# A change to a kernel

A Trainium2 kernel in raw Bass. Each change is traced through the code before it is run; then its result is given, and at the end why.

## The inputs

From the reference program:

~~~python
D_MODEL = 1024
BATCH = 1
SEQ = 1024
DEPTH = 1
DEC_BATCH = 8
DEC_SEQ = 8
PAST_LEN = 1024
PAGE_SIZE = 128
D_ATTN = D_MODEL // 2
D_SSM = D_MODEL - D_ATTN
H_A = 4
DV = D_ATTN // H_A
DQK = DV // 2
Q_BLOCK = 128
SSM_CH = 16
SSM_GROUPS = D_SSM // SSM_CH
SSM_P = 64
PEER_HEADS = 8
PEER_KEYS = 128
PEER_EXPERTS = PEER_KEYS * PEER_KEYS
PEER_TOPK = 16
PEER_DKEY = 256
PEER_DHALF = PEER_DKEY // 2
PEER_BLOCK = 128
ALPHA = (2.0 * DEPTH) ** 0.25
BETA = (8.0 * DEPTH) ** -0.25
EPS = 1e-5
MASK_VALUE = -1e30
kernel_name = "hymba_diffattn_s5_peer_step"
~~~

The reference program's inputs, by name, type and shape:

~~~text
x_prompt: float32 [1, 1024, 1024]
x_sample: float32 [8, 8, 1024]
cache_k: float32 [1, 80, 128, 4, 2, 64]
cache_v: float32 [1, 80, 128, 4, 128]
state_ssm_re: float32 [1, 8, 32, 64]
state_ssm_im: float32 [1, 8, 32, 64]
page_table: int32 [8, 8]
w_in: float32 [1, 1024, 2048]
lambda_q1: float32 [1, 64]
lambda_k1: float32 [1, 64]
lambda_q2: float32 [1, 64]
lambda_k2: float32 [1, 64]
attn_subln_g: float32 [1, 128]
ssm_lambda_re: float32 [1, 32, 64]
ssm_lambda_im: float32 [1, 32, 64]
ssm_log_dt: float32 [1, 32]
ssm_b_re: float32 [1, 32, 64, 16]
ssm_b_im: float32 [1, 32, 64, 16]
ssm_c_re: float32 [1, 32, 16, 64]
ssm_c_im: float32 [1, 32, 16, 64]
ssm_d: float32 [1, 32, 16]
ssm_w_glu: float32 [1, 512, 512]
ssm_b_glu: float32 [1, 512]
w_out: float32 [1, 1024, 1024]
ln1_g: float32 [1, 1024]
ln1_b: float32 [1, 1024]
peer_w_q: float32 [1, 1024, 2048]
peer_q_g: float32 [1, 256]
peer_sub_keys: float32 [1, 8, 2, 128, 128]
peer_u: float32 [1, 16384, 1024]
peer_v: float32 [1, 16384, 1024]
ln2_g: float32 [1, 1024]
ln2_b: float32 [1, 1024]
~~~

## The kernel

This version passes the check below. Parts that the changes do not touch are left out, as marked.

~~~python
import math
from contextlib import ExitStack
import numpy as np
import concourse.bass as bass
from concourse import mybir
from concourse.alu_op_type import AluOpType as ALU
F32 = mybir.dt.float32
I32 = mybir.dt.int32
U32 = mybir.dt.uint32
ACT = mybir.ActivationFunctionType
X = mybir.AxisListType.X
P = 128
DM = 1024
KC = DM // P
SEQ = 1024
NT = SEQ // P
DB, DS = 8, 8
SR = DB * DS
TR = SEQ + SR
DA = 512
H = 4
DQ = 64
DV = 128
G, C, SP_ = 32, 16, 64
GP = G // 2
L = 8
NCH = SEQ // L
NC = NCH + DB
PAST = 1024
PG = 8
EH = 8
TOP = 16
NK = EH * TOP
NKEY = 128
EPS = 1e-5
ALPHA = 2.0 ** 0.25
LAM_INIT = 0.8 - 0.6 * math.exp(0.0)
SLOPE = [2.0 ** (-8.0 * (h + 1) / H) for h in range(H)]
QSCALE = [DQ ** -0.5 / s for s in SLOPE]
MASKED = -1e34
LOW = -3.0e38
WB = SEQ - P
RING = 6
# ... lines 44 to 46 left out
MAGIC = 12582912.0
class Steps:
    def __init__(self, eng, sem):
        self.eng, self.sem, self.n = eng, sem, 0
    def __call__(self, ins):
        self.n += 1
        ins.then_inc(self.sem, 1)
        self.eng.wait_ge(self.sem, self.n)
    def restart(self):
        self.eng.sem_clear(self.sem)
        self.n = 0
def build(nc, a, o):
    top = ExitStack()
    with top:
        def alloc(ctx):
            def sb(name, shape, dt=F32):
                return ctx.enter_context(nc.sbuf_tensor(name, shape, dt))
            return sb
        sems = {}
        def sem(name):
            if name not in sems:
                sems[name] = top.enter_context(nc.semaphore(name))
            return sems[name]
        sb = alloc(top)
        ident = sb("ident", [P, P])
# ... lines 72 to 74 left out
        psum = top.enter_context(nc.psum_tensor("psum", [P, 8, 512], F32))
        bank = [psum[:, i, :] for i in range(8)]
        scr_q = nc.dram_tensor("scr_q", (P, H, TR), F32, kind="Internal").ap()
        scr_s = nc.dram_tensor("scr_s", (P, H, TR), F32, kind="Internal").ap()
        scr_u = nc.dram_tensor("scr_u", (G, C, L, NC), F32, kind="Internal").ap()
        scr_y = nc.dram_tensor("scr_y", (G, C, L, NC), F32, kind="Internal").ap()
        startup(nc, a, o, alloc, sem, ident, kT, vrows, neglam, bank, scr_q, scr_u, scr_y, scr_s)
        trunk(nc, a, o, alloc, sem, ident, kT, vrows, neglam, bank, psum, scr_q, scr_s)
def startup(nc, a, o, alloc, sem, ident, kT, vrows, neglam, bank, scr_q, scr_u, scr_y, scr_s):
    with ExitStack() as ctx:
# ... lines 85 to 100 left out
        BB = sb("BB", [P, 2, GP, C])
        bigA = sb("bigA", [P, G * P])
        bigB = sb("bigB", [P, 2 * GP * NC])
        CP = sb("CP", [P, 2, GP, L + 1, C])
        EX = sb("EX", [P, 2, GP, NCH])
# ... lines 106 to 108 left out
        BP = bigA[:, :].rearrange("p (n i j c) -> p n i j c", n=2, i=GP, j=L)
        T = bigA[:, :].rearrange("p (g c) -> p g c", g=G)
        W = bigB[:, 0:2 * GP * P].rearrange("p (i n c) -> p i n c", i=GP, n=2)
        HP = bigB[:, :].rearrange("p (n i c) -> p n i c", n=2, i=GP)
        K0 = tAB[0:C, :, :].rearrange("c a b -> c (a b)").rearrange("c (g m d) -> c g m d", g=G, m=L)
        V = kT[:, :, :].rearrange("p h t -> p (h t)").rearrange("p (n i c) -> p n i c", n=2, i=GP)
        U = vrows[:, :, :].rearrange("p t n -> p (t n)")[:, 0:G * NC].rearrange("p (g n) -> p g n", g=G)
# ... lines 116 to 125 left out
        CHUNK = [(0, 384), (384, 384), (768, TR - 768)]
        BLOCKS = [6, 7, 0, 1, 2, 3, 4, 5]
        U0, Q0, K_0, G0, V_0 = 0, 12, 24, 42, 62
        def rows_of(t):
            return P if t < NT else SR
        def glu_block(b):
            return (32 * b, 32) if b < 4 else (NCH, DB)
        def w_slot(i):
            return w[:, i % 3, :, :], f"w_in{i % 3}", 16 * (i // 3 + 1)
        with nc.Block() as block:
            @block.sync
            def _(sp):
                def w_load(i):
                    if i >= 3:
                        sp.wait_ge(sem("w_done"), i - 2)
                    sp.dma_start(w[:, i % 3, :, :], a["w_in"][BLOCKS[i]]).then_inc(sem(f"w_in{i % 3}"), 16)
                def x_load(c):
                    t0, n = CHUNK[c]
                    sp.dma_start(xT[:, :, t0:t0 + n], a["x_T"][:, :, t0:t0 + n]).then_inc(sem(f"xT_in{c}"), 16)
                def k_out(n):
                    blk, t = divmod(n, NT + 1)
                    rows = rows_of(t)
                    dst = k_rows[t * P:t * P + P, :] if t < NT else ks_rows
                    sp.wait_ge(sem("k_row"), n + 1)
                    sp.dma_start(dst[:, 256 * blk:256 * blk + 256], krow[:rows, n % 3, :]).then_inc(sem(f"k_out{n % 3}"), 16)
                def v_out(n):
                    blk, t = divmod(n, NT + 1)
                    rows = rows_of(t)
                    dst = v_rows[t * P:t * P + P, :] if t < NT else vs_rows
                    sp.wait_ge(sem("v_row"), n + 1)
                    sp.dma_start(dst[:, 256 * blk:256 * blk + 256], vrows[:rows, t, 256 * blk:256 * blk + 256])\
                      .then_inc(sem("v_out"), 16)
# ... lines 158 to 225 left out
            @block.gpsimd
            def _(pool):
                pool.memset(ident[:, :], 0.0).then_inc(sem("id0"), 1)
                pool.wait_ge(sem("id0"), 1)
                pool.affine_select(out=ident[:, :], in_=ident[:, :], compare_op=ALU.not_equal, fill=1.0,
                                   base=0, pattern=[[-1, P]], channel_multiplier=1).then_inc(sem("ident"), 1)
                pool.wait_ge(sem("ss_Wps"), 8)
                pool.memset(T, 0.0).then_inc(sem("T_zero"), 1)
            @block.tensor
            def _(pe):
                def ring(n):
                    if n >= 4:
                        pe.wait_ge(sem("z_ev"), n - 3)
                    return bank[n % 4]
                def columns(n, i, q, c):
                    slot, name, value = w_slot(i)
                    t0, cols = CHUNK[c]
                    pe.wait_ge(sem(name), value)
                    pe.wait_ge(sem(f"xT_in{c}"), 16)
                    out = ring(n)
                    for k in range(KC):
                        last = pe.matmul(out[:, 0:cols], slot[:, k, P * (q % 2):P * (q % 2) + P], xT[:, k, t0:t0 + cols],
                                         start=k == 0, stop=k == KC - 1)
                    last.then_inc(sem("z_ps"), 1)
                def rows(n, i, t):
                    slot, name, value = w_slot(i)
                    pe.wait_ge(sem(name), value)
                    r = rows_of(t)
                    out = ring(n)
                    for k in range(KC):
                        last = pe.matmul(out[:r, 0:256], xT[:, k, t * P:t * P + r], slot[:, k, :], start=k == 0, stop=k == KC - 1)
                    last.then_inc(sem("z_ps"), 1)
                def k_columns(n):
                    r = rows_of(n % (NT + 1))
                    pe.wait_ge(sem("k_row"), n + 1)
                    if n < 2:
                        pe.wait_ge(sem("ss_y"), GP // 3 + 1)
                    else:
                        pe.wait_ge(sem("k_Tcopied"), n - 1)
                    for c in range(2):
                        last = pe.transpose(bank[4 + n % 2][:, c * P:c * P + r], krow[:r, n % 3, c * P:(c + 1) * P], ident[:r, :r])
                    last.then_inc(sem("k_T"), 1)
# ... lines 268 to 353 left out
            def _(act):
# ... lines 355 to 368 left out
                def evict(n, u, scale):
# ... lines 370 to 374 left out
                    if u < 12:
                        ins = act.activation(st[:, u % 3, 0:cols].rearrange("p (j n) -> p j n", j=L),
                                             bank[n % 4][:, 0:cols].rearrange("p (n j) -> p j n", j=L), ACT.Copy)
                    else:
                        ins = act.activation(st[:, u % 3, 0:cols], bank[n % 4][:, 0:cols], ACT.Copy, scale=scale)
                    ins.then_inc(sem("z_ev"), 1)
# ... lines 381 to 431 left out
            def _(dve):
                step = Steps(dve, sem("dve_step"))
                tt, ts = dve.tensor_tensor, dve.tensor_scalar
                def cmul(ore, oim, ar, ai, br, bi, shape, neg_im=False):
# ... lines 436 to 445 left out
                    if neg_im:
                        step(tt(t1, t1, t2, ALU.add))
                        step(ts(oim, t1, -1.0, None, ALU.mult))
                    else:
                        step(tt(oim, t1, t2, ALU.add))
                dve.wait_ge(sem("lam_in"), 16)
# ... lines 452 to 587 left out
                u2 = B[:, 1, :, :].rearrange("p i c -> p (i c)")[:, 0:P].rearrange("p (b i) -> p b i", b=DB)
                for q, (x0, x1, op) in enumerate(((h0r, h0i, ALU.subtract), (h0i, h0r, ALU.add))):
                    tt(u1, x0, p8[0], ALU.mult)
                    step(tt(u2, x1, p8[1], ALU.mult))
                    step(tt(u1, u1, u2, op))
                    step(tt(tB[:, q * P:(q + 1) * P].rearrange("p (b i) -> p b i", b=DB), u1,
# ... lines 594 to 615 left out
                       .then_inc(sem("gl_mul"), 1)
def trunk(nc, a, o, alloc, sem, ident, kT, vrows, neglam, bank, psum, scr_q, scr_s):
    with ExitStack() as ctx:
        sb = alloc(ctx)
        w_out = sb("w_out_sb", [P, KC, DM])
        keysT = sb("keysT", [P, 2 * EH, NKEY])
        wq = sb("wq", [P, 2, KC, 2 * NKEY])
        lng = sb("lng", [P, 4, DM])
        subg = sb("subg", [P, DV])
        gk = sb("gk", [P, 2])
        bias = sb("bias", [P, SEQ + DS])
        qT = sb("qT", [P, H, P])
        oT = qT
        sT = sb("sT_t", [P, 4, P])
        E = sb("E", [P, 2 * SEQ])
        aT = sb("aT", [P, KC, P])
        x1 = sb("x1", [P, 2, DM])
        junk = sb("junk", [P, DM], mybir.dt.bfloat16)
        UV = sb("UV", [P, RING, 2 * DM])
        D = sb("D", [P, RING, SR])
        id2 = sb("id2", [P, SR])
        small = sb("small", [P, 64])
        bn = sb("bn", [P, 2, 6])
        mv = sb("mv", [P, 2])
        bn2 = sb("bn2", [P, 2, 6])
        mv2 = sb("mv2", [P, 2])
        qh = sb("qh", [P, 2 * NKEY])
        qTh = sb("qTh", [P, 2, P])
        sc = sb("sc", [P, 2, 2 * NKEY])
        sc2 = sb("sc2", [P, 2 * NKEY])
        cand = sb("cand", [P, TOP * TOP])
        vt = sb("vt", [P, 2 * EH, TOP])
        it = sb("it", [P, 2 * EH, TOP], U32)
        itf = sb("itf", [P, 2 * EH, TOP])
        best = sb("best", [P, EH, TOP])
        pos = sb("pos", [P, EH, TOP], U32)
        pf = sb("pf", [P, NK])
        key = sb("key", [P, NK])
        gcur = sb("gcur", [P, 2, NK])
        icur = sb("icur", [P, 2, NK], U32)
        iot_i = sc2[:, 0:TOP].bitcast(I32)
        iot = sb("iot", [P, TOP])
        acts = sb("acts", [P, RING])
        ge = sb("ge", [P, RING])
        wge = sb("wge", [P, RING])
        qbd = sb("qbd", [P, H, 64])
        vnew = sc[0:DS, :, :].rearrange("p a b -> p (a b)")
        PTn = sb("PTn", [DS, 64])
        sel = sb("sel", [64, P])
        rowc = sb("rowc", [64, 8])
        headm = sb("headm", [64, H])
        wm = sb("wm", [64, DS])
        rowi = sb("rowi", [64, 2], I32)
        pages = sb("pages", [1, DB * PG], I32)
        Kst = wq[:, :, :, :].rearrange("p s k n -> p s (k n)").rearrange("p s (g n) -> p s g n", n=DA)
        Ef = E[:, :]
        def S2(c, nk):
            return psum[:, 2 * c:2 * c + 2, :].rearrange("p b n -> p (b n)")[:, 0:nk]
        y_prompt = o[0].rearrange("b t d -> (b t) d")
        y_sample = o[1].rearrange("b t d -> (b t) d")
        ku = a["cache_k"].rearrange("d g t h c q -> (d g) t (h c q)")
        vu = a["cache_v"].rearrange("d g t h v -> (d g) t (h v)")
        table = a["peer_uv"]
        def wait(eng, name, value):
            if value > 0:
                eng.wait_ge(sem(name), value)
        def steps(t):
            return NK if t < NT else NK // 2
        def rows_of(t):
            return P if t < NT else SR
        def number(t, k):
            return NK * t + k
        def order(t):
            return range(EH) if t < NT else (0, 4, 1, 5, 2, 6, 3, 7)
        def groups(t):
            return ((0, 1), (1, 3), (3, 8)) if t < NT else ((0, 2), (2, 4), (4, 8))
        def group_of(t, k):
            p = k // TOP if t < NT else 2 * (k // TOP)
            return next(g for g, (p0, p1) in enumerate(groups(t)) if p < p1)
        def column(t, k):
            return k if t < NT else 2 * (k - k % TOP) + k % TOP
        def landed(n):
            return f"uv_in{n % RING}", 16 * (n // RING + 1)
        def sp_pages(sp, b, kind, half):
            for pg in range(4 * half, 4 * half + 4):
                page = sp.value_load(pages[0:1, PG * b + pg:PG * b + pg + 1], min_val=0, max_val=ku.shape[0] - 1)
                src, dst, name = (ku, Kst[:, pg // 4, pg % 4, :], f"s_K{half}") if kind == "k" else \
                    (vu, vrows[:, pg, :], "s_V")
                sp.dma_start(dst, src[bass.ds(page, 1), :, :].rearrange("g t n -> (g t) n")).then_inc(sem(name), 16)
        def sp_front(sp, t):
            wait(sp, "h_ready", 2 * t)
            rows = rows_of(t)
            sp.dma_start(qT[:, :, :rows], scr_q[:, :, t * P:t * P + rows]).then_inc(sem("q_in"), 16)
            sp.dma_start(sT[:, :, :rows], scr_s[:, :, t * P:t * P + rows]).then_inc(sem("sT_in"), 16)
            if t == NT:
                wait(sp, "pages_in", 16)
                wait(sp, "q_ps", EH * NT)
                sp_pages(sp, 0, "k", 0)
                sp_pages(sp, 0, "k", 1)
                for b in range(DB):
                    wait(sp, "s_O", b)
                    sp_pages(sp, b, "v", 0)
                    sp_pages(sp, b, "v", 1)
                    if b == 0:
                        wait(sp, "topk_done", EH * NT)
                    sp.dma_start(vnew, vrows[DS * b:DS * b + DS, NT, :]).then_inc(sem("vnew_in"), 16)
                    if b < DB - 1:
                        for half in range(2):
                            wait(sp, "s_KTps", 8 * b + 4 * half + 4)
                            sp_pages(sp, b + 1, "k", half)
                wait(sp, "s_KTps", 8 * DB)
            wait(sp, "y_out3", 16 * (t - 1))
            sp.dma_start(x1[:, t % 2, :], a["x_all"][t * P:(t + 1) * P, :]).then_inc(sem("xin"), 16)
            if t == 0:
                sp.dma_start(w_out[:, :, :], a["w_out"][0].rearrange("(k p) n -> p k n", p=P)).then_inc(sem("w_out_in"), 16)
                for n, name in enumerate(("ln1_g", "ln1_b", "ln2_g", "ln2_b")):
                    sp.dma_start(lng[:, n, :], a[name][0, :].partition_broadcast(P)).then_inc(sem("ln_in"), 16)
            for e in range(EH):
                wait(sp, "q_ps", 8 * t + e - 1)
                sp.dma_start(wq[:, e % 2, :, :], a["peer_w_q"][order(t)[e]]).then_inc(sem(f"wq_in{e % 2}"), 16)
                if t == NT and e == EH - 2:
                    sp_spread(sp, 0)
        def sp_spread(sp, g):
            if g == 0:
                wait(sp, "x1_ready", NT + 1)
                sp.dma_start(x1[SR:P, NT % 2, :], x1[0:SR, NT % 2, :]).then_inc(sem("spread"), 16)
            p0, p1 = groups(NT)[g]
            wait(sp, "cur_ready", 3 * NT + g + 1)
            for cur in (icur, gcur):
                pairs = cur[:, NT % 2, TOP * p0:TOP * p1].rearrange("p (q s k) -> p s q k", s=2, k=TOP)
                sp.dma_start(pairs[SR:P, 0, :, :], pairs[0:SR, 1, :, :]).then_inc(sem("spread"), 16)
        def pool_gather(pool, t, k):
            n = number(t, k)
            g = group_of(t, k)
            wait(pool, "cur_ready", 3 * t + g + 1)
            if t == NT:
                wait(pool, "spread", 16 + 32 * (g + 1))
            wait(pool, "vsum_done", n - RING + 1)
            pool.indirect_dma_start(out=UV[:, n % RING, :], out_offset=None, in_=table,
                                    in_offset=bass.IndirectOffsetOnAxis(ap=icur[:, t % 2, column(t, k):column(t, k) + 1], axis=0))\
                .then_inc(sem(f"uv_in{n % RING}"), 16)
        def pe_scores(pe, t, h):
            wait(pe, "q_in", 16 * t + 16)
            if h == 0:
                wait(pe, "sc_ready", EH * t)
            wait(pe, "aT_ready", 4 * t + h)
            nk = P * (t + 1)
            for c in range(2):
                for k0 in range(0, nk, 512):
                    n = min(512, nk - k0)
                    last = pe.matmul(bank[2 * c + k0 // 512][:, 0:n], qT[64 * c:64 * c + 64, h, :],
                                     kT[64 * c:64 * c + 64, h, k0:k0 + n], start=True, stop=True)
            last.then_inc(sem("scores"), 1)
        def pe_map_columns(pe, t, h):
            wait(pe, "map_ready", 4 * t + h + 1)
            nk = P * (t + 1)
            for j in range(t + 1):
                last = pe.transpose(bank[j // 4][:, j % 4 * P:(j % 4 + 1) * P], Ef[:, nk + j * P:nk + (j + 1) * P], ident[:, :])
            last.then_inc(sem("aT_ps"), 1)
        def pe_values(pe, t, h):
            wait(pe, "aT_ready", 4 * t + h + 1)
            for j in range(t + 1):
                last = pe.matmul(bank[4][:, h * DV:(h + 1) * DV], aT[:, j, :], vrows[:, j, h * DV:(h + 1) * DV],
                                 start=j == 0, stop=j == t)
            last.then_inc(sem("o_ready"), 1)
        def pe_sample_keys(pe, b, r):
            for pg in (2 * r, 2 * r + 1):
                if pg % 4 == 0:
                    wait(pe, f"s_K{pg // 4}", 64 * (b + 1))
                wait(pe, "s_KT", 8 * b + pg - 1)
                for h in range(H):
                    last = pe.transpose(bank[(3, 5)[pg % 2]][:, h * P:(h + 1) * P],
                                        Kst[:, pg // 4, pg % 4, h * P:(h + 1) * P], ident[:, :])
                last.then_inc(sem("s_KTps"), 1)
        def pe_sample_scores(pe, b, half):
            if half == 0:
                wait(pe, "q_in", 16 * NT + 16)
                wait(pe, "s_KT", 8 * b + 8)
                wait(pe, "s_qbd", b + 1)
                wait(pe, "s_Om", b)
            for e, (k0, n) in list(enumerate(((0, 512), (512, 512), (SEQ + DS * b, DS))))[half:2 * half + 1]:
                for h in range(H):
                    last = pe.matmul(bank[e][0:64, 0:n], qbd[:, h, :], kT[:, h, k0:k0 + n], start=h == 0, stop=h == H - 1)
            if half:
                last.then_inc(sem("s_scores"), 1)
        def pe_sample_map(pe, b):
            wait(pe, "s_exp", b + 1)
            for pg in range(PG):
                pe.transpose(bank[0][:, 64 * pg:64 * pg + 64], Ef[0:64, P * pg:P * pg + P], ident[0:64, 0:64])
            pe.transpose(bank[1][0:DS, 0:64], Ef[0:64, SEQ:SEQ + DS], ident[0:64, 0:64]).then_inc(sem("s_PTps"), 1)
        def pe_sample_values(pe, b):
            wait(pe, "s_PT", b + 1)
            wait(pe, "s_V", 128 * (b + 1))
            wait(pe, "vnew_in", 16 * (b + 1))
            for pg in range(PG):
                pe.matmul(bank[2][0:64, :], aT[:, pg, 0:64], vrows[:, pg, :], start=pg == 0, stop=False)
            pe.matmul(bank[2][0:64, :], PTn[:, :], vnew, start=False, stop=True).then_inc(sem("s_O"), 1)
        def pe_sample_sum(pe, b):
            wait(pe, "s_Om", b + 1)
            pe.matmul(bank[4][0:64, :], sel[:, 56 - DS * b:120 - DS * b], Ef[0:64, SEQ + 16:SEQ + 16 + DA],
                      start=b == 0, stop=b == DB - 1).then_inc(sem("s_acc"), 1)
        def pe_output(pe, t, r):
            rows = rows_of(t)
            if r == 3:
                wait(pe, "on_ready", t + 1)
                for h in range(H):
                    last = pe.transpose(bank[5][:, h * P:h * P + rows], Ef[:rows, h * P:(h + 1) * P], ident[:rows, :rows])
                last.then_inc(sem("oT_ps"), 1)
            if r in (5, 6):
                wait(pe, "oT_ready", t + 1)
                wait(pe, "sT_in", 16 * t + 16)
                wait(pe, "w_out_in", 16)
                e = r - 5
                for k in range(KC):
                    cols = (oT if k < 4 else sT)[:, k % 4, :rows]
                    last = pe.matmul(bank[e][:rows, :], cols, w_out[:, k, 512 * e:512 * e + 512],
                                     start=k == 0, stop=k == KC - 1)
                last.then_inc(sem("h_ready"), 1)
            if r == 13:
                wait(pe, "x1_ready", t + 1)
                for k in range(KC):
                    last = pe.transpose(bank[2 + k // 4][:, k % 4 * P:k % 4 * P + rows], x1[:rows, t % 2, k * P:(k + 1) * P],
                                        ident[:rows, :rows])
                last.then_inc(sem("x1T_ps"), 1)
        def pe_head(pe, t, e, r):
            n = EH * t + e
            rows = rows_of(t)
            if r == 0:
                if e == 0:
                    wait(pe, "x1T_ready", t + 1)
                wait(pe, f"wq_in{e % 2}", 64 * t + 16 * (e // 2) + 16)
                wait(pe, "q_copied", n)
                for k in range(KC):
                    last = pe.matmul(bank[4][:rows, 0:2 * NKEY], aT[:, k, :rows], wq[:, e % 2, k, :], start=k == 0, stop=k == KC - 1)
                last.then_inc(sem("q_ps"), 1)
            if r == 2:
                wait(pe, "q_copied", n + 1)
                for c in range(2):
                    last = pe.transpose(bank[5][:, c * P:c * P + rows], qh[:rows, c * NKEY:(c + 1) * NKEY], ident[:rows, :rows])
                last.then_inc(sem("qT_ps"), 1)
            if r == 4:
                wait(pe, "sc_ready", n)
                wait(pe, "qT_ready", n + 1)
                wait(pe, "keys_ready", 1)
                for c in range(2):
                    last = pe.matmul(bank[0][:rows, c * NKEY:(c + 1) * NKEY], qTh[:, c, :rows], keysT[:, 2 * order(t)[e] + c, :],
                                     start=True, stop=True)
                last.then_inc(sem("sc_ps"), 1)
        def pe_front(pe, t, f):
            if t < NT:
                h, r = divmod(f, AT)
                if h < H:
                    if r == 0:
                        pe_scores(pe, t, h)
                    if r == 8:
                        pe_map_columns(pe, t, h)
                    if r == 10:
                        pe_values(pe, t, h)
            else:
                b, r = divmod(f, ST)
                if 1 <= b <= DB and r == 2:
                    pe_sample_values(pe, b - 1)
# ... lines 878 to 963 left out
        def act_combine(act, t, g, r):
            rows = rows_of(t)
            p0, p1 = groups(t)[g]
            if r == 1:
                wait(act, "qs_ready", 3 * t + g + 1)
                act.activation(small[:rows, 40 + p0:40 + p1], small[:rows, 32 + p0:32 + p1], ACT.Sqrt).then_inc(sem("qr_ready"), 1)
            if r == 3:
                wait(act, "lg_ready", 3 * t + g + 1)
                act.activation(gcur[:rows, t % 2, TOP * p0:TOP * p1].rearrange("p (e k) -> p e k", k=TOP), best[:rows, p0:p1, :],
                               ACT.Exp).then_inc(sem("ex_ready"), 1)
        def act_front(act, t, f):
            if t < NT:
                h, r = divmod(f, AT)
                if h < H:
                    act_attention(act, t, h, r)
            else:
                act_sample(act, *divmod(f, ST))
            act_output(act, t, f - base(t))
            for e, r in heads_at(t, f):
                act_head(act, t, e, r)
            for g in range(3):
                act_combine(act, t, g, f - combine_at(t, g))
        def act_expert(act, t, k):
            n = number(t, k)
            j = n % RING
            wait(act, "dot_done", n + 1)
            act.activation(ge[:, j:j + 1], acts[:, j:j + 1], ACT.Gelu).then_inc(sem("gelu_done"), 1)
            wait(act, "gelu_done", n + 1)
            act.activation(wge[:, j:j + 1], ge[:, j:j + 1], ACT.Copy, scale=gcur[:, t % 2, column(t, k):column(t, k) + 1])\
               .then_inc(sem("gated"), 1)
            wait(act, "gated", n + 1)
            act.activation(D[:, j, :], id2[:, :], ACT.Copy, scale=wge[:, j:j + 1])\
               .then_inc(sem("diag_done"), 1)
        def act_finish(act, t, part):
            if part == 0:
                wait(act, "var2_ready", t + 1)
                rows = rows_of(t)
                act.activation(small[:rows, 19:20], small[:rows, 18:19], ACT.Sqrt).then_inc(sem("sd2_ready"), 1)
            if part == 1:
                wait(act, "y_ready", t + 1)
                dst = y_prompt[t * P:(t + 1) * P, :] if t < NT else y_sample
                act.dma_start(dst, x1[:rows_of(t), t % 2, :]).then_inc(sem("y_out3"), 16)
        def dve_attention(dve, step, t, h, r):
            nk = P * (t + 1)
# ... lines 1008 to 1024 left out
        def dve_sample_setup(dve, step):
            wait(dve, "aT_ps", 4 * NT)
            step(dve.tensor_scalar(bias[0:64, 0:WB], bias[0:64, 0:WB], rowc[:, 6:7], None, ALU.add))
            step(dve.tensor_scalar(bias[0:64, WB:SEQ], bias[0:64, WB - P:WB], float(P), None, ALU.add))
            step(dve.tensor_scalar(bias[0:64, SEQ:], iot[0:64, 0:DS], rowc[:, 0:1], None, ALU.subtract))
            step(dve.tensor_scalar(wm[:, 0:DS], bias[0:64, SEQ:], 0.0, MASKED, ALU.is_gt, ALU.mult))
            step(dve.tensor_tensor(bias[0:64, SEQ:], bias[0:64, SEQ:], wm[:, 0:DS], ALU.add))
        def dve_sample(dve, step, b, r):
# ... lines 1033 to 1041 left out
            if b < DB and r == 5:
                wait(dve, "s_acc", b)
                wait(dve, "s_scores", b + 1)
                S = psum[0:64, 0:3, :].rearrange("p b n -> p (b n)")[:, 0:SEQ + DS]
# ... lines 1046 to 1060 left out
        def layer_norm(dve, step, x, rows, gain, stats, agg, col, var_sem, sd_sem, n, part):
# ... lines 1062 to 1074 left out
            if part == 2:
                return dve.tensor_tensor(x[:rows, :], x[:rows, :], lng[:rows, gain + 1, :], ALU.add)
        def dve_output(dve, step, t, r):
            rows = rows_of(t)
            x = x1[:, t % 2, :]
            if r == 0:
                if t < NT:
                    wait(dve, "o_ready", 4 * t + 4)
                else:
                    wait(dve, "s_acc", DB)
                step(dve.tensor_copy(Ef[:rows, 0:DA], bank[4][:rows, :]))
# ... lines 1086 to 1103 left out
                wait(dve, "h_ready", 2 * t + 2)
                for e in range(2):
                    ins = dve.scalar_tensor_tensor(out=x[:rows, 512 * e:512 * e + 512], in0=x[:rows, 512 * e:512 * e + 512],
                                                   scalar=ALPHA, in1=bank[e][:rows, :], op0=ALU.mult, op1=ALU.add)
                step(ins)
            if r in (10, 11, 12):
                ins = layer_norm(dve, step, x, rows, 0, bn, mv, 16, "var_ready", "sd_ready", t + 1, r - 10)
                if r == 12:
                    ins.then_inc(sem("x1_ready"), 1)
        def dve_topk(dve, step, src, scratch, vals, idxs):
            step(dve.max(vals[:, 0:8], src))
            step(dve.max_index(idxs[:, 0:8], vals[:, 0:8], src))
            step(dve.match_replace(scratch, vals[:, 0:8], src, LOW))
            step(dve.max(vals[:, 8:16], scratch))
            step(dve.max_index(idxs[:, 8:16], vals[:, 8:16], scratch))
        def dve_head(dve, step, t, e, r):
            rows = rows_of(t)
            if r in (6, 7):
                c = r - 6
                wait(dve, "sc_ready", EH * t + e + 1)
                dve_topk(dve, step, sc[:rows, e % 2, c * NKEY:(c + 1) * NKEY], sc2[:rows, 0:NKEY],
                         vt[:rows, 2 * e + c, :], it[:rows, 2 * e + c, :])
                if c:
                    dve.sem_inc(sem("topk_done"), 1)
            if r == 8:
                cv = cand[:rows, :].rearrange("p (i j) -> p i j", i=TOP)
                step(dve.tensor_tensor(cv, vt[:rows, 2 * e, :].rearrange("p (i u) -> p i u", u=1).broadcast_to((rows, TOP, TOP)),
                                       vt[:rows, 2 * e + 1, :].rearrange("p (u j) -> p u j", u=1).broadcast_to((rows, TOP, TOP)),
                                       ALU.add))
            if r == 9:
                dve_topk(dve, step, cand[:rows, :], sc2[:rows, :], best[:rows, e, :], pos[:rows, e, :])
        def dve_combine(dve, step, t, g, r):
            rows = rows_of(t)
            p0, p1 = groups(t)[g]
            ng = p1 - p0
            cols = slice(TOP * p0, TOP * p1)
            eq = Ef[:rows, 0:ng * TOP * TOP].rearrange("p (e k i) -> p e k i", e=ng, k=TOP)
            scale = small[:rows, 40 + p0:40 + p1]
            top = small[:rows, 48 + p0:48 + p1]
            def wide(v):
                return v.rearrange("p (e u) -> p e u", u=1).broadcast_to((rows, ng, TOP))
            if r == 0:
                wait(dve, "q_copied", EH * t + p1)
                dve.tensor_scalar(small[:rows, 32 + p0:32 + p1], small[:rows, 24 + p0:24 + p1], 1.0 / (2 * NKEY), EPS,
                                  ALU.mult, ALU.add).then_inc(sem("qs_ready"), 1)
                step(dve.tensor_copy(itf[:rows, 2 * p0:2 * p1, :], it[:rows, 2 * p0:2 * p1, :]))
            if r == 2:
                wait(dve, "qr_ready", 3 * t + g + 1)
                step(dve.reciprocal(scale, scale))
                step(dve.tensor_copy(top, best[:rows, p0:p1, 0]))
                step(dve.tensor_tensor(best[:rows, p0:p1, :], best[:rows, p0:p1, :], wide(top), ALU.subtract))
                dve.tensor_tensor(best[:rows, p0:p1, :], best[:rows, p0:p1, :], wide(scale), ALU.mult)\
                   .then_inc(sem("lg_ready"), 1)
            for c, (op, n) in enumerate(((ALU.logical_shift_right, 4), (ALU.bitwise_and, 15))):
                if r == 2 * c:
                    step(dve.tensor_scalar(icur[:rows, t % 2, cols], pos[:rows, p0:p1, :].rearrange("p e k -> p (e k)"), n, None, op))
                    step(dve.tensor_copy(pf[:rows, cols], icur[:rows, t % 2, cols]))
                    step(dve.tensor_tensor(eq, pf[:rows, cols].rearrange("p (e k u) -> p e k u", e=ng, u=1)
                                           .broadcast_to((rows, ng, TOP, TOP)),
                                           iot[:rows, :].rearrange("p (a b i) -> p a b i", a=1, b=1).broadcast_to((rows, ng, TOP, TOP)),
                                           ALU.is_equal))
                if r == 2 * c + 1:
                    keys = itf[:rows, 2 * p0:2 * p1, :].rearrange("p (e c) i -> p e c i", c=2)[:, :, c:c + 1, :]\
                        .broadcast_to((rows, ng, TOP, TOP))
                    step(dve.tensor_tensor(eq, eq, keys, ALU.mult))
                    step(dve.reduce_sum((key, pf)[c][:rows, cols], eq, X))
            if r == 4:
                step(dve.scalar_tensor_tensor(out=key[:rows, cols], in0=key[:rows, cols], scalar=float(NKEY), in1=pf[:rows, cols],
                                              op0=ALU.mult, op1=ALU.add))
                wait(dve, "ex_ready", 3 * t + g + 1)
                gates = gcur[:rows, t % 2, cols].rearrange("p (e k) -> p e k", e=ng)
                step(dve.reduce_sum(top, gates, X))
                step(dve.reciprocal(top, top))
                step(dve.tensor_tensor(gates, gates, wide(top), ALU.mult))
                step(dve.tensor_copy(icur[:rows, t % 2, cols], key[:rows, cols]))
                dve.sem_inc(sem("cur_ready"), 1)
        def dve_front(dve, step, t, f):
            if t < NT:
                h, r = divmod(f, AT)
                if h < H:
                    dve_attention(dve, step, t, h, r)
            else:
                if f == 0:
                    dve_sample_setup(dve, step)
                dve_sample(dve, step, *divmod(f, ST))
            dve_output(dve, step, t, f - base(t))
            for e, r in heads_at(t, f):
                dve_head(dve, step, t, e, r)
            for g in range(3):
                dve_combine(dve, step, t, g, f - combine_at(t, g))
        def dve_expert(dve, t, k):
            n = number(t, k)
            dve.wait_ge(sem(landed(n)[0]), landed(n)[1])
            wait(dve, "dot_done", n)
            dve.tensor_tensor_reduce(out=junk[:, :], in0=UV[:, n % RING, 0:DM], in1=x1[:, t % 2, :], scale=1.0,
                                     scalar=0.0, op0=ALU.mult, op1=ALU.add, accum_out=acts[:, n % RING:n % RING + 1])\
               .then_inc(sem("dot_done"), 1)
        def dve_sum(dve, step, t):
            x = x1[:, t % 2, :]
            wait(dve, "vsum_done", number(t, steps(t)))
            wait(dve, "dot_done", number(t, steps(t)))
            halves = ((0, 0), (1, 1)) if t < NT else ((0, 0), (0, 1))
            for e in range(2):
                for d, r in halves:
                    q = 64 * (e ^ r)
                    out = x[64 * d:64 * d + 64, 512 * e:512 * e + 512]
                    scale = ALPHA if t < NT or r == 0 else 1.0
                    step(dve.scalar_tensor_tensor(out=out, in0=out, scalar=scale, in1=bank[6 + r][q:q + 64, :],
                                                  op0=ALU.mult, op1=ALU.add))
            dve.sem_inc(sem("sum_read"), 1)
        def dve_finish(dve, step, t, part):
            ins = layer_norm(dve, step, x1[:, t % 2, :], rows_of(t), 2, bn2, mv2, 18, "var2_ready", "sd2_ready", t + 1, part)
            if part == 2:
                ins.then_inc(sem("y_ready"), 1)
        AT = 12
        ST = 6
        def base(t):
            return 4 * AT if t < NT else ST * DB + 6
        def heads_from(t, e):
            return base(t) + 15 + (5 if t < NT else 4) * e
        def heads_at(t, f):
            return [(e, f - heads_from(t, e)) for e in range(EH) if 0 <= f - heads_from(t, e) < 10]
        def combine_at(t, g):
            return heads_from(t, groups(t)[g][1] - 1) + 10
        def lead(t):
            return combine_at(t, 0) + 5
        def fronts(t, k):
            own = [(t, lead(t) + k)]
            return own + [(t + 1, k - NK + lead(t + 1))] if t < NT and k >= NK - lead(t + 1) else own
        with nc.Block() as block:
            @block.sync
            def _(sp):
                sp.dma_start(pages[:, :], a["page_table"].rearrange("(o b) g -> o (b g)", o=1)).then_inc(sem("pages_in"), 16)
                sp.dma_start(keysT[:, :, :], a["peer_keys"]).then_inc(sem("keys_in"), 16)
                with nc.allow_non_contiguous_dma(reason="1 KB in all"):
                    sp.dma_start(gk[:, :], a["peer_q_g"][0].rearrange("(c d) -> d c", c=2)).then_inc(sem("keys_in"), 16)
                sp.dma_start(subg[:, :], a["attn_subln_g"][0, :].partition_broadcast(P)).then_inc(sem("keys_in"), 16)
                for t in range(NT + 1):
                    sp_front(sp, t)
                sp_spread(sp, 1)
                sp_spread(sp, 2)
                sp.wait_ge(sem("y_out3"), 16 * (NT + 1))
            @block.gpsimd
            def _(pool):
                pool.iota(Ef[:, 0:SEQ].bitcast(I32), [[1, SEQ]], base=P - SEQ, channel_multiplier=-1).then_inc(sem("iota"), 1)
                pool.iota(iot_i, [[1, TOP]], base=0, channel_multiplier=0).then_inc(sem("iota"), 1)
                pool.iota(rowi[:, :], [[0, 2]], base=0, channel_multiplier=1).then_inc(sem("iota"), 1)
                pool.memset(qbd[:, :, :], 0.0).then_inc(sem("iota"), 1)
                for t in range(NT + 1):
                    for k in range(steps(t)):
                        pool_gather(pool, t, k)
            @block.tensor
            def _(pe):
                for f in range(lead(0)):
                    pe_front(pe, 0, f)
                for t in range(NT + 1):
                    for k in range(steps(t)):
                        for u, f in fronts(t, k):
                            pe_front(pe, u, f)
                        pe_expert(pe, t, k)
            @block.scalar
            def _(act):
                for f in range(lead(0)):
                    act_front(act, 0, f)
                for t in range(NT + 1):
                    for k in range(steps(t)):
                        act_expert(act, t, k)
                        for u, f in fronts(t, k):
                            act_front(act, u, f)
                        if t and k in (4, 7):
                            act_finish(act, t - 1, (k - 4) // 3)
                act_finish(act, NT, 0)
                act_finish(act, NT, 1)
            @block.vector
            def _(dve):
                step = Steps(dve, sem("dve_step3"))
                dve.wait_ge(sem("keys_in"), 48)
                dve.wait_ge(sem("iota"), 4)
                step(dve.tensor_copy(bias[:, 0:SEQ], Ef[:, 0:SEQ].bitcast(I32)))
                step(dve.tensor_scalar(Ef[:, 0:SEQ], bias[:, 0:SEQ], 0.0, MASKED, ALU.is_gt, ALU.mult))
                step(dve.tensor_tensor(bias[:, 0:SEQ], bias[:, 0:SEQ], Ef[:, 0:SEQ], ALU.add))
                step(dve.tensor_copy(iot[:, :], iot_i))
                step(dve.tensor_tensor(id2[:, :], ident[:, 0:SR], ident[:, SR:P], ALU.add))
                step(dve.tensor_scalar(subg[:, :], subg[:, :], 1.0 - LAM_INIT, None, ALU.mult))
                for c in range(2):
                    ins = dve.tensor_scalar(keysT[:, :, :].rearrange("p (e c) n -> p c e n", c=2)[:, c, :, :],
                                            keysT[:, :, :].rearrange("p (e c) n -> p c e n", c=2)[:, c, :, :],
                                            gk[:, c:c + 1], None, ALU.mult)
                step(ins)
                dve.sem_inc(sem("keys_ready"), 1)
                q, slope, mw, hf, cf, rf = (rowc[:, n:n + 1] for n in range(6))
                step(dve.tensor_copy(rf, rowi[:, 0:1]))
                for dst, sh, mask in ((q, 0, DS - 1), (cf, 3, 1), (hf, 4, H - 1)):
                    step(dve.tensor_scalar(rowi[:, 1:2], rowi[:, 0:1], sh, mask, ALU.arith_shift_right, ALU.bitwise_and))
                    step(dve.tensor_copy(dst, rowi[:, 1:2]))
                step(dve.tensor_tensor(rowc[:, 6:7], rf, q, ALU.subtract))
                step(dve.tensor_scalar(rowc[:, 6:7], rowc[:, 6:7], float(SEQ - P - PAST), None, ALU.add))
                step(dve.tensor_scalar(mw, neglam[0:64, :], -1.0, None, ALU.add))
                step(dve.tensor_scalar(mw, mw, cf, 1.0, ALU.mult, ALU.add))
                step(dve.tensor_scalar(headm[:, :], iot[0:64, 0:H], hf, None, ALU.is_equal))
                step(dve.tensor_scalar(slope, headm[:, 0:1], SLOPE[0], None, ALU.mult))
                for h in range(1, H):
                    step(dve.scalar_tensor_tensor(out=slope, in0=headm[:, h:h + 1], scalar=SLOPE[h], in1=slope,
                                                  op0=ALU.mult, op1=ALU.add))
                step(dve.memset(sel[:, :], 0.0))
                step(dve.tensor_scalar(sel[:, 56:56 + DS], iot[0:64, 0:DS], q, None, ALU.is_equal))
                for f in range(lead(0)):
                    dve_front(dve, step, 0, f)
                for t in range(NT + 1):
                    for k in range(steps(t)):
                        if t and k == 2:
                            dve_sum(dve, step, t - 1)
                        dve_expert(dve, t, k)
                        for u, f in fronts(t, k):
                            dve_front(dve, step, u, f)
                        if t and k in (3, 5, 6):
                            dve_finish(dve, step, t - 1, (3, 5, 6).index(k))
                dve_sum(dve, step, NT)
                for part in range(3):
                    dve_finish(dve, step, NT, part)
_INS = ["x_all", "x_T", "cache_k", "cache_v", "page_table", "w_in", "lambdas", "attn_subln_g", "ssm_prm", "ssm_d",
        "ssm_w_glu", "ssm_b_glu", "w_out", "ln1_g", "ln1_b", "peer_w_q", "peer_q_g", "peer_keys", "peer_uv",
        "ln2_g", "ln2_b"]
_OUTS = [(1, SEQ, DM), (DB, DS, DM), (1, 1, SEQ, H, 2, DQ), (1, 1, SEQ, H, DV), (1, 1, G, SP_), (1, 1, G, SP_),
         (1, DB, DS, H, 2, DQ), (1, DB, DS, H, DV), (1, DB, G, SP_), (1, DB, G, SP_)]
def kernel(**inputs):
    import numpy as _np
    import concourse.bacc as _bacc
    from concourse import mybir as _mybir
    from concourse.bass_utils import run_bass_kernel_spmd as _run
    nc = _bacc.Bacc("TRN2", target_bir_lowering=False, num_devices=1)
    data = {n: _np.ascontiguousarray(v) for n, v in inputs.items()}
    xp, xs = data.pop("x_prompt"), data.pop("x_sample")
    data["x_all"] = _np.concatenate([xp.reshape(SEQ, DM), xs.reshape(SR, DM), _np.zeros((P - SR, DM), xp.dtype)])
    data["x_T"] = _np.ascontiguousarray(data["x_all"][:TR].T.reshape(KC, P, TR).transpose(1, 0, 2))
    data["w_in"] = _np.ascontiguousarray(data["w_in"][0].reshape(KC, P, 8, 256).transpose(2, 1, 0, 3))
    data["lambdas"] = _np.stack([data.pop(f"lambda_{n}")[0] for n in ("q1", "k1", "q2", "k2")])
    cols = [data.pop(f"ssm_lambda_{n}")[0].reshape(GP, P).T for n in ("re", "im")]
    cols.append(_np.repeat(data.pop("ssm_log_dt")[0].reshape(GP, 2).T, SP_, axis=0))
    for n in ("re", "im"):
        cols.append(data.pop(f"ssm_b_{n}")[0].reshape(GP, P, C).transpose(1, 0, 2).reshape(P, GP * C))
    for n in ("re", "im"):
        cols.append(data.pop(f"ssm_c_{n}")[0].reshape(GP, 2, C, SP_).transpose(1, 3, 0, 2).reshape(P, GP * C))
    for n in ("re", "im"):
        cols.append(data.pop(f"state_ssm_{n}")[0].reshape(DB, GP, P).transpose(2, 0, 1).reshape(P, DB * GP))
    data["ssm_prm"] = _np.ascontiguousarray(_np.concatenate(cols, axis=1))
    data["ssm_d"] = _np.ascontiguousarray(data["ssm_d"][0].T)
    data["ssm_b_glu"] = _np.ascontiguousarray(data["ssm_b_glu"][0].reshape(4, P).T)
    data["ssm_w_glu"] = _np.ascontiguousarray(data["ssm_w_glu"][0].reshape(4, P, DA).transpose(1, 0, 2))
    data["peer_uv"] = _np.concatenate([data.pop("peer_u")[0], data.pop("peer_v")[0]], axis=1)
    data["peer_keys"] = _np.ascontiguousarray(data.pop("peer_sub_keys")[0].transpose(3, 0, 1, 2)).reshape(P, 2 * EH, NKEY)
    data["peer_w_q"] = _np.ascontiguousarray(data["peer_w_q"][0].reshape(KC, P, EH, 2 * NKEY).transpose(2, 1, 0, 3))
    arrays, ins = {}, {}
    for n in _INS:
        arrays[f"in_{n}"] = data[n]
        ins[n] = nc.dram_tensor(f"in_{n}", data[n].shape, _mybir.dt.from_np(data[n].dtype), kind="ExternalInput").ap()
    outs = [nc.dram_tensor(f"out_{i}", shape, _mybir.dt.float32, kind="ExternalOutput").ap()
            for i, shape in enumerate(_OUTS)]
    build(nc, ins, outs)
    r = _run(nc, [arrays], core_ids=[0])
    return tuple(r.results[0][f"out_{i}"] for i in range(len(_OUTS)))
~~~

## The check

Each version is built for the chip and then run in the instruction-level simulator with its race detector on. The run must end, and the outputs must be finite and agree with the reference within bounds. A version can fail by a data race, a semaphore race, a deadlock, NaN or inf, wrong values, a read of memory that it has not written, or a refusal by the build. The simulator fills memory that was never written with NaN and refuses most reads of bytes that still belong to an earlier tile.

## Change 1, to the kernel above

~~~diff
--- before.py
+++ after.py
@@ -1226,7 +1226,7 @@
         def combine_at(t, g):
             return heads_from(t, groups(t)[g][1] - 1) + 10
         def lead(t):
-            return combine_at(t, 0) + 5
+            return combine_at(t, 1) + 5
         def fronts(t, k):
             own = [(t, lead(t) + k)]
             return own + [(t + 1, k - NK + lead(t + 1))] if t < NT and k >= NK - lead(t + 1) else own
~~~

### Trace

1. There is one hunk, one line. `lead(t)` changes from `combine_at(t, 0) + 5` to `combine_at(t, 1) + 5`. `lead` sets how many front steps run before a tile's experts, and `fronts` uses it to place the remaining steps. No buffer, bank or shape changes. Only the order of fronts against experts moves on PE, ACT and DVE, and with it the moment of each `cur_ready`, `q_ps` and `x1_ready`.

2. Numbers for t<8: `base`=48 and `heads_from`=63+5e. The groups (0,1),(1,3),(3,8) give `combine_at`=73, 83, 108, so `lead` goes from 78 to 88. For t=8: `base`=54 and `heads_from`=69+4e. The groups (0,2),(2,4),(4,8) give 83, 91, 107, so `lead` goes from 88 to 96.

3. Does a tile's tail still end before the next front begins? Own steps end at f=112, which is k=24. Tile t+1 starts at k=128-88=40, or k=32 for tile 8. E, `best`, `it`, `vt` and `small` of tile t are therefore finished first. f stays continuous: 87 at k=127, then 88 at k=0. No step is skipped or doubled.

4. Are the gates ready when gathered? Group 2 of a prompt tile first matters at k=48, and its `cur_ready` comes at k=24. Group 1 (k=16) is ready before the loop. `icur` and `gcur` alternate on `t % 2`; tile t+1 writes the slot of tile t-1, whose experts have ended. These close.

5. Is x1 freed in time? `wait(sp, "y_out3", 16 * (t - 1))` needs tile t-2 stored. `act_finish` does that at k=7 of loop t-1, while tile t's front begins at k=40 (k=32 for tile 8). That wait does not block the schedule.

6. Could SP block on tile 8? `sp_spread(sp, 0)` sits between the wq loads of e=6 and e=7 and waits for `cur_ready` 25, given at f=87. `pe_head` e=7 begins at f=97, so no cycle arises. For every printed wait the shift moves the three compute engines alike. The bodies left out cannot be checked here.

7. The remaining cross-queue consumer is the counter `spread`. `sp_spread(sp, 0)` issues three DMAs (x1, `icur`, `gcur`), 16 each, 48 in all. `sp_spread(sp, 1)` adds 32, making 80, and `sp_spread(sp, 2)` makes 112. Pool waits `16 + 32 * (g + 1)`: 48 for k=0..15, 80 for k=16..31, 112 after. SP itself never waits for `spread`; only `wait(sp, "cur_ready", 3 * NT + g + 1)` separates the batches.

8. Was Pool's wait of 48 ordered before batch 1 under the old lead? `cur_ready` 26 came at f=91+4=95, k=7 of loop 8. DVE had by then passed `dve_expert(8, 0)`, which waits for a gather issued after the wait of 48. Batch 2 came at f=111, k=23, after `dve_expert(8, 16)` and hence after the wait of 80. Both orders held.

9. With lead 96, f=95 falls at k=127 of loop 7, before any expert of tile 8. DVE raises `cur_ready` 26 without needing gather (8, 0). SP then needs only the wq load of e=7, whose `q_ps` wait of 70 concerns heads 0..5 (head 5 starts at f=89). It can issue batch 1 while batch 0 is in flight.

10. Can the wait of 48 then be met by other increments? The Trainium skill, on DMA engines, says a DMA's completions arrive engine by engine, that DMAs on one queue complete in no guaranteed order, and that a wait on a shared count can pass early on a later DMA's increments. So 48 may be reached with part of batch 0 unlanded. Nothing orders Pool's wait before batch 1's increments.

11. Batch 2 repeats the fault: f=111 is now k=15, and `dve_expert(8, 15)` implies only the wait of 48, because gather 16 carries the wait of 80. So batch 2 is unordered with that wait.

12. Weighing: the consequence would be a gather reading rows 64..127 of `icur`, or a dot product reading x1, before the copy lands. That is a data race behind the counter. The missing order on `spread` exists on every schedule, while early bytes depend on timing. No deadlock or space fault was found. The forecast is a semaphore race on `spread`.

Verdict before the run: it fails with a semaphore race (chance of passing: 8 in 100).

### Result

The version failed with a semaphore race.

~~~text
SemaphoreRace: SP (I-4513) increments semaphore 177:spread from 48 to 64 and is not ordered after Pool (I-9641)'s wait for it >= 48, which can be met by SP (I-4506) (incremented it to 16), SP (I-4508) (incremented it to 32), SP (I-4509) (incremented it to 48) and also by SP (I-4508) (incremented it to 32), SP (I-4509) (incremented it to 48) and this update: on hardware the wait may pass after either.
~~~

## Trying a fix

Step 10 found it: Pool's (I-9641) wait for 48 counts SP's batch 0, I-4506, I-4508 and I-4509, yet batch 1's I-4513 (48 to 64) can replace I-4506. The new `lead` exposes this. SP must order each batch after the previous count; step 11's batch 2 included.

~~~diff
--- before.py
+++ after.py
@@ -740,4 +740,6 @@
                 wait(sp, "x1_ready", NT + 1)
                 sp.dma_start(x1[SR:P, NT % 2, :], x1[0:SR, NT % 2, :]).then_inc(sem("spread"), 16)
+            if g > 0:
+                wait(sp, "spread", 16 + 32 * g)
             p0, p1 = groups(NT)[g]
             wait(sp, "cur_ready", 3 * NT + g + 1)
~~~

SP now waits for 48 before batch 1 and for 80 before batch 2, so each later increment follows every increment that Pool's earlier wait counts. The totals 48, 80 and 112 stay, and no semaphore is added. Earlier batches finish without Pool, so no cycle arises. The remaining risk is a second race from the longer lead in a left-out body; the printed tile slots and counters recount cleanly. Chance of passing: 88 in 100.

The patched version passed the check.

The pass confirms the patched version under the simulator's check; it was not run on a chip. The patch cures the fault and keeps the longer `lead`, giving up the overlap of one batch's copies with the next. The wait for 80 was not tested alone. "SP must order" is too strong: Pool's earlier wait ordered before the next batch would also do. "Finish without Pool" holds only for tile-8 gathers; tile 7's are still needed.

## Why change 1 failed

The deciding rule is in the message and agrees with the Trainium skill on DMA engines: DMAs in flight together finish in no fixed order, so a later copy can fill a shared count. Where a wait counts DMAs, an increment that it does not count is safe only when ordered after that wait, or after the increments it counted. Before the change `dve_expert(8, 0)` and `dve_expert(8, 16)` gave the first order. A chip can be harmed too: data of batch 0 may be used before it lands; that effect is not run.

The trace in hindsight. The forecast was right. Steps 8 to 10 decided it, and they hold.

Step 7 is false in "only `wait(sp, "cur_ready", 3 * NT + g + 1)` separates the batches": between batches 0 and 1 SP also meets the `q_ps` wait of 70 for e=7, as step 9 itself says. Step 3 is too wide in naming `small`: `act_finish` still uses its columns 18 and 19 for tile t at k=4 of loop t+1, after the front of tile t+1 has begun; the message does not concern them.

Step 11's second gap (f=111 at k=15, against the wait of 80) recounts correctly but is not named by the message; in the patched version SP waits for 80 before it issues batch 2. Step 6 left the unprinted bodies unchecked; the passing run settles that doubt for the simulator.

To carry over. When a change moves work earlier relative to a consumer, check every cumulative semaphore fed by several DMA batches: find the dependency that kept a later batch behind the earlier wait, or behind the increments which that wait counts, and recount whether one of these two orders still holds.
